# A change to a kernel

A Trainium2 kernel in raw Bass. Each change is traced through the code before it is run; then its result is given, and at the end why.

## The inputs

From the reference program:

~~~python
D_MODEL = 1024
BATCH = 1
SEQ = 1024
DEPTH = 2
DEC_BATCH = 8
DEC_SEQ = 4
PAST_LEN = 2048
PAGE_SIZE = 128
N_A_LAYERS = DEPTH // 2
N_B_LAYERS = DEPTH - N_A_LAYERS
SSM_GROUP = 16
SSM_GROUPS = D_MODEL // SSM_GROUP
SSM_STATE = 64
DT_MIN = 1e-3
DT_MAX = 1e-1
HEAD_DIM = 64
HEADS_PER_BRANCH = D_MODEL // HEAD_DIM
KV_HEADS_PER_BRANCH = 4
Q_PER_KV = HEADS_PER_BRANCH // KV_HEADS_PER_BRANCH
BRANCHES = ((128, 1), (512, 4), (2048, 16))
N_BRANCH = len(BRANCHES)
Q_WIDTH = N_BRANCH * HEADS_PER_BRANCH * HEAD_DIM
KV_WIDTH = N_BRANCH * 2 * KV_HEADS_PER_BRANCH * HEAD_DIM
ATTN_OUT = HEADS_PER_BRANCH * HEAD_DIM
D_FF = 4 * D_MODEL
ROPE_THETA = 10000.0
NORM_EPS = 1e-6
MAX_Q_BLOCK = 128
kernel_name = "yoco_s5_dilated_swa_decode_step"
~~~

The reference program's inputs, by name, type and shape:

~~~text
x_prompt: float32 [1, 1024, 1024]
x_sample: float32 [8, 4, 1024]
cache_kv_w128: float32 [8, 128, 2, 4, 64]
cache_kv_w512: float32 [8, 512, 2, 4, 64]
cache_kv_w2048: float32 [8, 2048, 2, 4, 64]
state_ssm_re: float32 [1, 8, 64, 64]
state_ssm_im: float32 [1, 8, 64, 64]
norm_mix: float32 [2, 1024]
norm_ffn: float32 [2, 1024]
ssm_a_re: float32 [1, 64, 64]
ssm_a_im: float32 [1, 64, 64]
ssm_log_dt: float32 [1, 64]
ssm_b_re: float32 [1, 64, 64, 16]
ssm_b_im: float32 [1, 64, 64, 16]
ssm_c_re: float32 [1, 64, 16, 64]
ssm_c_im: float32 [1, 64, 16, 64]
ssm_d: float32 [1, 1024]
w_glu: float32 [1, 1024, 2048]
kv_norm: float32 [1024]
w_kv: float32 [1024, 1536]
w_q: float32 [1, 1024, 3072]
w_o: float32 [1, 1024, 1024]
w_up: float32 [2, 1024, 4096]
w_down: float32 [2, 4096, 1024]
final_norm: float32 [1024]
~~~

## The kernel

This version passes the check below. Parts that the changes do not touch are left out, as marked.

~~~python
import concourse.bass as bass
from concourse import mybir
from contextlib import ExitStack
F32 = mybir.dt.float32
F32R = mybir.dt.float32r
ACT = mybir.ActivationFunctionType
ALU = mybir.AluOpType
AX = mybir.AxisListType
D = 1024
SEQ = 1024
NS, TS = 8, 4
NSMP = NS * TS
NT = SEQ + NSMP
KT = D // 128
TG, TW = 3, NT // 3
G, PST, GC = 64, 64, 16
NQ = G // 2
L = 8
NCH = SEQ // L
# ... lines 20 to 22 left out
EPS = 1e-6
# ... lines 24 to 26 left out
H_AT = 0
# ... lines 28 to 33 left out
HIDL_AT = HIDH_AT + 4 * NT * 4
RAW_AT = HIDL_AT + 4 * NT * 4
# ... lines 36 to 45 left out
class Chain:
    def __init__(self, eng, sem, n=0):
        self.eng, self.sem, self.n = eng, sem, n
    def __call__(self, ins):
        self.n += 1
        ins.then_inc(self.sem, 1)
# ... lines 52 to 61 left out
        self.ps = ctx.enter_context(nc.psum_tensor("PS", [128, 8, 512], F32))
# ... lines 63 to 80 left out
    def at(self, name, shape, dt, offset):
        return self.nc.alloc_sbuf_tensor_at(name, shape, dt, offset=self.base + offset)
    def dram(self, name, shape):
        return self.nc.dram_tensor(name, shape, F32).ap()
class Ahead:
# ... lines 86 to 89 left out
    def load(self, sp, slot=None):
        for at, dst, src in self.loads:
            if slot is None or at == slot:
                sp.dma_start(dst, src).then_inc(self.w_in[at], 16)
    def hi(self, act, slot=None):
        for s in range(2) if slot is None else (slot,):
            act.wait_ge(self.w_in[s], self.per_slot)
            self.nc.scalar.activation(self.m.wh[:, s, :], self.m.raw[:, s, :], ACT.Copy).then_inc(self.w_hi, 1)
    def lo(self, dve, slot=None):
        for s in range(2) if slot is None else (slot,):
            dve.wait_ge(self.w_hi, s + 1)
            self.nc.vector.tensor_tensor(self.m.wl[:, s, :], self.m.raw[:, s, :], f32(self.m.wh[:, s, :]),
                                         ALU.subtract).then_inc(self.w_lo, 1)
# ... lines 103 to 105 left out
class Norm:
    def __init__(self, nc, m, gain, at, frees=0, sums=0):
# ... lines 108 to 110 left out
        self.x_free, self.x_hi, self.x_lo, self.squared, self.gathered, self.parts, self.summed, self.mean, self.final = m.norm_signals
# ... lines 112 to 116 left out
    def hi(self, act, k):
        scale = 1.0 if self.gain is None else self.m.gain[:, self.gain, k:k + 1]
        self.nc.scalar.activation(self.m.xh[:, k, :], self.m.h[:, k, :], ACT.Copy, scale=scale).then_inc(self.x_hi, 1)
    def lo(self, dve, k):
        m = self.m
        dve.wait_ge(self.x_hi, self.at8 + k + 1)
        if self.gain is None:
            ins = self.nc.vector.tensor_tensor(m.xl[:, k, :], m.h[:, k, :], f32(m.xh[:, k, :]), ALU.subtract)
        else:
            ins = self.nc.vector.scalar_tensor_tensor(out=m.xl[:, k, :], in0=m.h[:, k, :], scalar=m.gain[:, self.gain, k:k + 1],
                                                      in1=f32(m.xh[:, k, :]), op0=ALU.mult, op1=ALU.subtract)
        ins.then_inc(self.x_lo, 1)
# ... lines 129 to 141 left out
    def split_sum(self, dve):
# ... lines 143 to 145 left out
        self.nc.vector.tensor_tensor(self.sqr[:, 1, :], self.sq[:, 1, :], f32(self.sqr[:, 0, :]), ALU.subtract).then_inc(self.parts, 1)
    def sum_up(self, pe, outs):
        pe.wait_ge(self.parts, self.at2 + 2)
        for out, lo in outs:
# ... lines 150 to 152 left out
        mm.then_inc(self.summed, 1)
# ... lines 154 to 177 left out
def mlp_phase(nc, m, block, phase, ahead, norm, free, w_up, w_down, tail):
# ... lines 179 to 181 left out
    sig = Signals(m, phase)
# ... lines 183 to 209 left out
    def _(act):
        def split_hi(c, j):
            act.wait_ge(w_in[j % 2], 16 * (2 * c + j // 2) + 16)
            nc.scalar.activation(m.wh[:, j % 2, :], m.raw[:, j % 2, :], ACT.Copy).then_inc(w_hi, 1)
# ... lines 214 to 232 left out
    def _(dve):
        def split_lo(c, j):
            dve.wait_ge(w_hi, 4 * c + j + 1)
            nc.vector.tensor_tensor(m.wl[:, j % 2, :], m.raw[:, j % 2, :], f32(m.wh[:, j % 2, :]),
                                    ALU.subtract).then_inc(w_lo, 1)
        def mean(part):
            dve.wait_ge(norm.summed, norm.sums + part + 1)
            if part == 0:
                ins = nc.vector.tensor_scalar(m.rs[:, 0:SEQ].rearrange("p (b n) -> p b n", b=2), m.ps[:, 6:8, :], 1.0 / D, EPS,
                                              ALU.mult, ALU.add)
            else:
                ins = nc.vector.tensor_scalar(m.rs[:, SEQ:NT], m.ps[:, 6, 0:NSMP], 1.0 / D, EPS, ALU.mult, ALU.add)
            ins.then_inc(norm.mean, 1)
        norm.split_sum(dve)
        def body(c):
            first = isinstance(c, int) and c == 0
            for j in range(4):
                if j < 2:
                    for i in (2 * j, 2 * j + 1):
# ... lines 252 to 258 left out
                        nc.vector.tensor_tensor(m.hidl[:, i, :], m.tmp[:, 1, :], f32(m.hidh[:, i, :]),
                                                ALU.subtract).then_inc(hid_lo, 1)
# ... lines 261 to 337 left out
    sig = Signals(m, phase)
# ... lines 339 to 341 left out
def mix_product_phase(nc, m, block, phase, w, gated, ahead, norm, w_next, before=None, ready=None):
    NB = KT if gated else KT // 2
    sig = Signals(m, phase)
# ... lines 345 to 373 left out
    def _(act):
        def split_hi(b2, s):
            act.wait_ge(w_in[s], per_load * b2 + per_load)
            nc.scalar.activation(m.wh[:, s, :], m.raw[:, s, :], ACT.Copy).then_inc(w_hi, 1)
# ... lines 378 to 403 left out
    def _(dve):
        def split_lo(n, s):
            dve.wait_ge(w_hi, n + 1)
            nc.vector.tensor_tensor(m.wl[:, s, :], m.raw[:, s, :], f32(m.wh[:, s, :]),
                                    ALU.subtract).then_inc(w_lo, 1)
# ... lines 409 to 496 left out
SEG = 8
NSEG = NCH // SEG
# ... lines 499 to 502 left out
class S5Mem:
    def __init__(self, m):
        at = m.at
# ... lines 506 to 512 left out
        self.urs = at("URS", [NS, (G + 2) * TS * GC], F32, XS_AT)
        self.xs = at("XS", [128, NCH + 1, 2, NQ], F32, XS_AT)
        self.bblk = at("BBLK", [128, NQ, 2, 32], F32, RAW_AT)
        self.ksb = at("KSB", [128, KT, 128], F32, RAW_AT + 8192)
        self.ysr = at("YSR", [128, KT, TS, 32], F32, XR_AT)
        self.stmp = at("STMP", [128, 2, NS, NQ], F32, WT_AT)
        self.u2 = at("U2", [128, G * UC + 24], F32, U2_AT)
        self.sxt = at("SXT", [NS, TS, D], F32, RAW_AT)
        self.cst = at("CST", [128, 2, 8, PST], F32, XS_AT + 16896)
        self.braw = at("BRAW", [128, 2, NQ, GC], F32, XS_AT + 20992)
        self.arow = at("AROW", [NQ, 3, 128], F32, XS_AT + 25088)
        self.dgr = at("DGR", [NQ, 2, 32], F32, XS_AT + 26624)
        self.ldt = at("LDT", [NQ, 2], F32, XS_AT + 26880)
        self.h0r = at("H0R", [128, 2, 2, 128], F32, XS_AT + 27136)
        self.grow = at("GROW", [1, 2, NQ * GC], F32, XS_AT + 29184)
        self.grows = at("GROWS", [48, 128], F32, XS_AT + 33280)
        self.xr = [at("XR", [128, 2, 512], F32, XR_AT), at("XR2", [128, 2, 512], F32, RAW_AT + 12288)]
        self.pt = at("PT", [128, 2, SEG, NQ], F32, XR_AT + 4096)
        self.strow = at("STROW", [128, 6, 128], F32, XR_AT)
        self.gs = at("GS", [128, KT, NSMP], F32, GS_AT)
        self.pw = at("PW", [128, 2, 9, NQ], F32, PW_AT)
        self.cri = at("CRI", [128, 2, NQ, GC], F32, CRI_AT)
        self.lam = at("LAM", [128, 2, 2, NQ], F32, LAM_AT)
# ... lines 536 to 544 stand in the diff
        self.pa = at("PA", [128, 1024], F32, H_AT + 12288)
        self.pb = at("PB", [128, 1024], F32, H_AT + 16384)
        self.bb = at("BB", [128, 2, NQ, GC], F32, H_AT + 20480)
        self.junk = at("JUNK", [128, 2, D], F32, H_AT + 24576)
        self.one = at("ONE", [1, 64], F32, H_AT + 32768)
        self.dgmask = at("DGMASK", [32, GC], F32, H_AT + 33024)
    def xr_of(self, u):
        return self.xr[u % 4 // 2][:, u % 2]
    def states(self, lo):
        return self.xs[:, lo:lo + NCH].rearrange("p (s i) a q -> p s i a q", i=SEG)
# ... lines 555 to 558 left out
def bc(ap, axis, n):
    v = ap.unsqueeze(axis)
    shape = list(v.shape)
    shape[axis] = n
    return v.to_broadcast(shape)
class S5:
    def __init__(self, nc, m, s):
        sig = Signals(m, "s5")
# ... lines 567 to 570 left out
        self.dt_row, self.row_t, self.h_t, self.c_t, self.gb_t, self.step_v, self.act_v, self.c_kept, self.params = (
            sig(n) for n in ("dt_row", "row_t", "h_t", "c_t", "gb_t", "step_v", "act_v", "c_kept", "params"))
        self.sq_smp, self.local, self.carried, self.k_out = (sig(n) for n in ("sq_smp", "local", "carried", "k_out"))
        self.squared, self.rs_step, self.root, self.u_rows, self.u_smp, self.u_zero, self.b_zero = (
            sig(n) for n in ("squared", "rs_step", "root", "u_rows", "u_smp", "u_zero", "b_zero"))
        self.u_turned, self.u_kept, self.s_turned, self.us_kept, self.et_ready, self.et_turned, self.e_kept = (
            sig(n) for n in ("u_turned", "u_kept", "s_turned", "us_kept", "et_ready", "et_turned", "e_kept"))
        self.inc_done, self.inc_kept, self.w_ready, self.t_zero = (sig(n) for n in ("inc_done", "inc_kept", "w_ready", "t_zero"))
        self.xr_in = [sig(f"xr_in{b}") for b in range(4)]
# ... lines 580 to 586 stand in the diff
        pe.wait_ge(self.gelu, 2 * k + 2)
        for t in range(L):
            mm = self.nc.tensor.transpose(self.m.ps[:, 2 * (k % 3) + t // 4, 128 * (t % 4):128 * (t % 4) + 128], self.s.y1[:, k, t, :], self.m.ident[:])
        mm.then_inc(self.y_turned, 1)
def s5_phase(nc, m, block, s, f, a, outs, ahead):
    ps = m.ps
    S = lambda i: s.scr[:, i, :]
    xp = a["x_prompt"][0].rearrange("(p t) d -> p t d", p=128)
    xs_rows = a["x_sample"].rearrange("n t d -> (n t) d")
    UNITS = 2 * (L + 1)
    OWN_KEPT = range(3, KT - 1)
    def unit(u):
        return u % (L + 1), 1 - u // (L + 1)
    def h_rows(u):
        return 128 if unit(u)[0] < L else NSMP
    def set_of(x):
        return slice(TS, TS + L) if x else slice(0, TS)
    def bank4(lo, n):
        return ps[:, lo:lo + n, :].rearrange("p b n -> p (b n)")
    def y_view(k, r):
        return s.y1[:, k].rearrange("p t (x r c) -> p r x t c", r=2, c=GC)[:, r]
    @block.sync
    def _(sp):
        sp.dma_start(m.ident[:], a["c_ident"]).then_inc(f.ident_in, 16)
        for i, n in enumerate(("re", "im")):
            sp.dma_start(s.arow[:, i, :], a["ssm_a_" + n][0].rearrange("(q r) p -> q (r p)", r=2)).then_inc(f.row_in, 16)
        sp.dma_start(s.ldt[:], a["ssm_log_dt"][0].rearrange("(q r) -> q r", r=2)).then_inc(f.row_in, 16)
        for i, n in enumerate(("ssm_d", "norm_mix")):
            sp.dma_start(s.dgr[:, i, :], a[n][0].rearrange("(q x) -> q x", x=32)).then_inc(f.row_in, 16)
        sp.dma_start(s.sxt[:], a["x_sample"]).then_inc(f.smp_in, 16)
        for t in range(L):
            sp.dma_start(s.xt[:, t, :], xp[:, t, :]).then_inc(f.x_in[t // 2], 16)
        sp.wait_ge(f.t_zero, 1)
        sp.wait_ge(f.k_kept, 4)
        tv = s.t[:].rearrange("p (m x r) n -> p m x r n", x=4, r=2)
        for t in range(L):
# ... lines 623 to 630 stand in the diff
            sp.dma_start(outs[8 + i].rearrange("a b (q r) p -> (a b q) (r p)", r=2), s.strow[0:NQ, i, :]).then_inc(f.st_out, 16)
            ov = outs[10 + i].rearrange("a n (q r) p -> (a n q) (r p)", r=2)
            for j in range(2):
                sp.dma_start(ov[128 * j:128 * j + 128, :], s.strow[:, 2 + 2 * i + j, :]).then_inc(f.st_out, 16)
        sp.wait_ge(f.st_out, 96)
    @block.gpsimd
    def _(pool):
        pool.dma_start(s.grow[:], a["norm_mix"][0:1].rearrange("l (q r c) -> l r q c", r=2, c=GC)).then_inc(f.g_in, 16)
        for i, n in enumerate(("re", "im")):
            pool.dma_start(s.braw[:, i], a["ssm_b_" + n][0].rearrange("(q r) p c -> (r p) q c", r=2)).then_inc(f.b_in, 16)
        for i, n in enumerate(("re", "im")):
            pool.dma_start(s.cst[:, i], a["ssm_c_" + n][0].rearrange("(b g) c p -> (g c) b p", g=8)).then_inc(f.c_in, 16)
        for i, n in enumerate(("re", "im")):
            hv = a["state_ssm_" + n][0].rearrange("n (q r) p -> (n q) (r p)", r=2)
            pool.dma_start(s.h0r[:, i], hv.rearrange("(j x) y -> x j y", j=2)).then_inc(f.h_in, 16)
        for i, n in enumerate(("norm_mix", "norm_ffn")):
# ... lines 647 to 649 left out
        step = Chain(pool, f.rs_step)
        for x in range(2):
# ... lines 652 to 654 left out
            else:
                pool.wait_ge(f.squared, L)
# ... lines 657 to 665 left out
        pool.wait_ge(f.u_rows, L)
# ... lines 667 to 669 left out
        def load_x(u):
            t, half = unit(u)
            src = xp[:, t, :] if t < L else xs_rows
            pool.dma_start(s.xr_of(u)[0:h_rows(u), :], src[:, 512 * half:512 * half + 512]).then_inc(f.xr_in[u % 4], 16)
# ... lines 674 to 676 left out
        pool.wait_ge(f.inc_done, NQ)
        nc.gpsimd.memset(s.t[:], 0.0).then_inc(f.t_zero, 1)
        pool.wait_ge(f.t_zero, 1)
        pool.wait_ge(f.inc_kept, NQ // 2)
        lam4 = [bc(s.pw[:, i, 4, :], 1, NS) for i in range(2)]
        for i, op in enumerate((ALU.subtract, ALU.add)):
# ... lines 683 to 685 left out
            ins = nc.gpsimd.tensor_tensor(s.sx[:, i], s.sx[:, i], s.stmp[:, 0], ALU.add)
            if i == 0:
                step(ins)
        ins.then_inc(f.s_state, 1)
        for u in range(4, UNITS):
            pool.wait_ge(f.h_turned, u - 3)
            load_x(u)
    @block.scalar
    def _(act):
# ... lines 695 to 717 left out
        def keep_e(ch):
            act.wait_ge(f.et_turned, ch + 1)
            nc.scalar.activation(s.e[:, 4 * ch:4 * ch + 4].rearrange("p q i s -> p (q i s)"), bank4(6, 2), ACT.Copy).then_inc(f.e_kept, 1)
        def keep_u(b):
            act.wait_ge(f.u_turned, b + 1)
            nc.scalar.activation(s.u2v()[:, 4 * b:4 * b + 4, 0:NCH], ps[:, b % 4, :].rearrange("p (g j) -> p g j", j=NCH),
                                 ACT.Copy).then_inc(f.u_kept, 1)
        def keep_sample():
# ... lines 726 to 730 left out
            nc.scalar.activation(s.u2v()[0:64, G - 1, NCH + NS:UC], ps[0:64, 5, 0:NS], ACT.Copy).then_inc(f.us_kept, 1)
        def keep_increments(p):
# ... lines 733 to 736 left out
            nc.scalar.activation(s.sx[:, :, :, 2 * p:2 * p + 2].rearrange("p i n q -> p n i q"), v[:, NCH:NCH + NS],
                                 ACT.Copy).then_inc(f.inc_kept, 1)
# ... lines 739 to 751 left out
        for r, half in enumerate((slice(0, 64), slice(64, 128))):
            for i in range(2):
                src = ps[half, 2 + 2 * i:4 + 2 * i, :].rearrange("p b (q r c) -> p (b q) r c", r=2, c=GC)[:, :, r, :]
                nc.scalar.activation(s.cri[half, i], src, ACT.Copy, scale=-1.0 if i else 1.0).then_inc(f.c_kept, 1)
        act.wait_ge(f.h_t, 1)
        nc.scalar.activation(s.h0[:].rearrange("p i n q -> p (i n q)"), ps[:, 1, :], ACT.Copy)
        nc.scalar.activation(m.gain[:].rearrange("p a k -> p (a k)")[:, 0:48], ps[:, 7, 0:48], ACT.Copy).then_inc(f.c_kept, 1)
# ... lines 759 to 768 left out
        act.wait_ge(f.u_rows, L)
# ... lines 770 to 773 left out
            if ch == 0:
                keep_sample()
        for p in range(16):
            keep_increments(p)
        for b in range(4):
            act.wait_ge(f.k_done, b + 1)
            nc.scalar.activation(s.ksb[:, 2 * b:2 * b + 2].rearrange("p m n -> p (m n)"),
                                 ps[:, 4 + b % 2, 0:256], ACT.Copy).then_inc(f.k_kept, 1)
# ... lines 782 to 806 stand in the diff
                                 ps[:, 6 + r, :].rearrange("p (k t c) -> p k t c", k=KT, c=GC),
                                 ACT.Gelu_apprx_tanh).then_inc(f.ys_rows, 1)
        act.wait_ge(f.ys_turned, 1)
        nc.scalar.activation(s.gs[:].rearrange("p k (n t) -> p k t n", t=TS),
                             bank4(6, 2).rearrange("p (k t x) -> p k t x", k=KT, t=TS)[:, :, :, 0:NS], ACT.Copy).then_inc(f.ys_kept, 1)
        ahead.hi(act, 0)
        act.wait_ge(f.ys_kept, 1)
        for k in range(KT + 1):
            if k == 6:
                ahead.hi(act, 1)
            if k < KT:
                for r in range(2):
                    if k in OWN_KEPT:
                        act.wait_ge(f.summed, 2 * (k - OWN_KEPT[0]) + r + 1)
                        src = y_view(k, r)
                    else:
                        act.wait_ge(f.y_done, k + 1)
                        src = ps[:, 2 * (k % 3) + r, :].rearrange("p (x t c) -> p x t c", x=4, c=GC)
                    nc.scalar.activation(y_view(k, r), src, ACT.Gelu_apprx_tanh).then_inc(f.gelu, 1)
            if k:
                act.wait_ge(f.y_turned, k)
                nc.scalar.activation(m.xh[:, k - 1, SEQ:NT], s.gs[:, k - 1], ACT.Copy)
                nc.scalar.activation(m.xh[:, k - 1, 0:SEQ], bank4(2 * ((k - 1) % 3), 2), ACT.Copy).then_inc(f.x_hi, 1)
    @block.vector
    def _(dve):
        step = Chain(dve, f.step_v)
# ... lines 833 to 846 left out
        nc.vector.tensor_tensor(s.dgmask[:], m.ident[0:32, 0:GC], m.ident[0:32, GC:2 * GC], ALU.add).then_inc(f.set0, 1)
# ... lines 848 to 855 left out
        for part in PI_PARTS:
# ... lines 857 to 910 left out
        def make_e(ch):
            qs = slice(4 * ch, 4 * ch + 4)
# ... lines 913 to 915 left out
            for i, (x, y, op) in enumerate(((0, 1, ALU.subtract), (1, 0, ALU.add))):
# ... lines 917 to 920 left out
                ins = nc.vector.tensor_tensor(s.et[:, ch % 2, :, i], v(s.pa), v(s.pb), op)
                if i == 0:
                    step(ins)
            ins.then_inc(f.et_ready, 1)
# ... lines 925 to 928 left out
        for r in range(2):
            half = slice(64 * r, 64 * r + 64)
            nc.vector.tensor_copy(s.bblk[half, :, :, 16 * r:16 * r + 16], s.bb[half].rearrange("p i q c -> p q i c")).then_inc(f.params, 1)
        dve.wait_ge(f.c_kept, 5)
        dve.wait_ge(f.u_turned, 16)
        for ch in range(4):
            qs = slice(8 * ch, 8 * ch + 8)
            v = lambda ap: ap[:].rearrange("p (q t c) -> p q t c", q=8, t=L)
            pv = [bc(s.pw[:, i, 1:9, qs].rearrange("p t q -> p q t"), 3, GC) for i in range(2)]
            cr, nci = (bc(s.cri[:, i, qs, :], 2, L) for i in range(2))
            for i, (x, z, op) in enumerate(((cr, nci, ALU.add), (nci, cr, ALU.subtract))):
                nc.vector.tensor_tensor(v(s.pa), pv[0], x, ALU.mult)
                step(nc.vector.tensor_tensor(v(s.pb), pv[1], z, ALU.mult))
                ins = nc.vector.tensor_tensor(s.w[:, qs, i], v(s.pa), v(s.pb), op)
                if i == 0:
                    step(ins)
            ins.then_inc(f.w_ready, 1)
            dve.wait_ge(f.w_ready, ch + 1)
        for i in range(2):
            nc.vector.tensor_copy(s.pt[:, i, 0, :], s.pw[:, i, 8, :])
            nc.vector.tensor_copy(s.lam[:, 0, i], s.pw[:, 0, 8, :])
        nc.vector.tensor_copy(s.lam[:, 1, 0], s.pw[:, 1, 8, :])
        step(nc.vector.tensor_scalar(s.lam[:, 1, 1], s.pw[:, 1, 8, :], -1.0, None, ALU.mult))
# ... lines 952 to 963 stand in the diff
            lam = bc(s.lam[:].rearrange("p b a q -> p b (a q)"), 1, NSEG)
            step(nc.vector.tensor_tensor(tt[:].rearrange("p s b a q -> p s b (a q)"), lam, x, ALU.mult))
            step(nc.vector.tensor_tensor(after[:, :, i], after[:, :, i], tt[:, :, 0], ALU.add))
            ins = nc.vector.tensor_tensor(after[:, :, i], after[:, :, i], tt[:, :, 1, ::-1], ALU.add)
            if i < SEG - 1:
                step(ins)
        ins.then_inc(f.local, 1)
        dve.wait_ge(f.local, 1)
        dve.wait_ge(f.s_state, 1)
        for j in range(SEG, NCH, SEG):
            step(nc.vector.tensor_tensor(s.ct[:], s.lam_seg[:], bc(s.xs[:, j], 1, 2), ALU.mult))
            step(nc.vector.tensor_tensor(s.xs[:, j + SEG], s.xs[:, j + SEG], s.ct[:, 0], ALU.add))
            ins = nc.vector.tensor_tensor(s.xs[:, j + SEG], s.xs[:, j + SEG], s.ct[:, 1, ::-1], ALU.add)
            if j < NCH - SEG:
                step(ins)
        ins.then_inc(f.carried, 1)
        def keep_states():
            dve.wait_ge(f.st_t, 1)
            dve.wait_ge(f.h_kept, UNITS)
            nc.vector.tensor_copy(s.strow[0:NQ, 0:2, :].rearrange("p i n -> p (i n)"), ps[0:NQ, 6, 0:256])
            nc.vector.tensor_copy(s.strow[:, 2:6, :].rearrange("p i n -> p (i n)"), ps[:, 7, :]).then_inc(f.st_kept, 1)
        def low(k):
            dve.wait_ge(f.x_hi, k + 1)
            nc.vector.tensor_tensor(m.xl[:, k, SEQ:NT], s.gs[:, k], f32(m.xh[:, k, SEQ:NT]), ALU.subtract)
            nc.vector.tensor_tensor(m.xl[:, k, 0:SEQ], bank4(2 * (k % 3), 2), f32(m.xh[:, k, 0:SEQ]), ALU.subtract).then_inc(f.x_lo, 1)
            if k == 3:
                ahead.lo(dve, 0)
        def sum_own(k):
            dve.wait_ge(f.y_done, k + 1)
            for r in range(2):
                v = ps[:, 2 * (k % 3) + r, :].rearrange("p (x t c) -> p x t c", x=4, c=GC)
                nc.vector.tensor_tensor(y_view(k, r), v, y_view(k, r), ALU.add).then_inc(f.summed, 1)
# ... lines 996 to 1023 stand in the diff
    @block.tensor
    def _(pe):
        tr = nc.tensor.transpose
        pe.wait_ge(f.ident_in, 16)
        pe.wait_ge(f.dt_row, 1)
        for i in range(3):
            tr(ps[:, 0, 32 * i:32 * i + 32], s.arow[:, i, :], m.ident[0:NQ, 0:NQ])
        tr(ps[0:32, 0, 96:128], s.dgr[:, 0, :], m.ident[0:NQ, 0:NQ]).then_inc(f.row_t, 1)
# ... lines 1032 to 1059 left out
        def turn_u(b):
            if b == 0:
                pe.wait_ge(f.u_rows, L)
# ... lines 1063 to 1097 left out
        pe.wait_ge(f.params, 2)
        for b in range(4):
            pe.wait_ge(f.w_ready, b + 1)
            if b >= 2:
                pe.wait_ge(f.k_kept, b - 1)
            for mq in range(2 * b, 2 * b + 2):
# ... lines 1104 to 1112 left out
                for i in range(2):
                    for x in range(4):
                        q = 4 * mq + x
                        mm = nc.tensor.matmul(out[x][:, GC:128], s.bblk[:, q, i, :], s.w[:, q, i, 0:L - 1, :].rearrange("p t c -> p (t c)"),
                                              start=(i == 0), stop=(i == 1))
            mm.then_inc(f.k_done, 1)
        def sample_out(k, x, r, n):
            return ps[32 * x:32 * x + n, 6 + r, 64 * k:64 * k + 64]
        def turn_x(u):
            n = h_rows(u)
            pe.wait_ge(f.xr_in[u % 4], 16 * (u // 4 + 1))
            if u >= 4:
                pe.wait_ge(f.h_kept, u - 3)
            else:
                pe.wait_ge(f.inc_kept, NQ // 2)
            for k in range(4):
                mm = tr(ps[:, u % 4, 128 * k:128 * k + n], s.xr_of(u)[0:n, 128 * k:128 * k + 128], m.ident[0:n, 0:n])
            mm.then_inc(f.h_turned, 1)
        def take_u(k):
            if k in OWN_KEPT:
                if k - 3 in OWN_KEPT:
                    pe.wait_ge(f.own_kept, 2 * (k - 3 - OWN_KEPT[0]) + 2)
            elif k > 3:
                pe.wait_ge(f.x_lo, k - 2)
            for j in range(8):
                g = 8 * k + j
# ... lines 1139 to 1148 stand in the diff
                for x in range(4):
                    g = 8 * k + 2 * x + r
# ... lines 1151 to 1159 stand in the diff
                    for x in range(4):
                        half, q = slice(64 * r, 64 * r + 64), 4 * k + x
# ... lines 1162 to 1168 stand in the diff
        for k in range(KT):
            for t in range(TS):
                for x in range(4):
                    rows = slice(32 * x, 32 * x + 32)
                    c = 128 * (k % 4) + 32 * t
                    mm = nc.tensor.matmul(ps[rows, 6 + k // 4, c:c + 32], s.ysr[rows, k, t, :], m.ident[rows, rows],
                                          start=True, stop=True)
        mm.then_inc(f.ys_turned, 1)
        pe.wait_ge(f.carried, 1)
        pe.wait_ge(f.s_state, 1)
        pe.wait_ge(f.ys_kept, 1)
        for i in range(2):
            tr(ps[0:NQ, 6, 128 * i:128 * i + 128], s.xs[:, NCH, i, :], m.ident[:])
            for j in range(2):
                mm = tr(ps[:, 7, 128 * (2 * i + j):128 * (2 * i + j) + 128],
# ... lines 1184 to 1190 stand in the diff
                for i in range(2):
                    for r in range(2):
                        half, q = slice(64 * r, 64 * r + 64), 4 * k + x
                        mm = nc.tensor.matmul(ps[:, 2 * (k % 3) + r, 128 * x:128 * x + 128], s.xs[half, 0:NCH, i, q],
                                              s.w[half, q, i].rearrange("p t c -> p (t c)"),
                                              start=(k in OWN_KEPT and x == 0 and i == 0), stop=(x == 3 and i == 1))
            mm.then_inc(f.y_done, 1)
            if k:
                f.turn_y(pe, k - 1)
                if k + 1 < KT and k + 1 not in OWN_KEPT and k + 1 > 2:
# ... lines 1201 to 1207 left out
class AttnMem:
    def __init__(self, m):
        at = m.at
        self.qt = at("QT", [128, 2, 2, SEQ], F32, H_AT)
        self.pts = at("PTS", [128, 2, 4, 256], F32, H_AT + 16384)
# ... lines 1213 to 1231 left out
        self.qs = at("QS", [128, 3, 8, NSMP], F32, TOP_AT + 768)
# ... lines 1233 to 1236 left out
        self.cc = at("CC", [128, 10, NTT, 4], F32, TOP_AT + 9728)
# ... lines 1238 to 1305 left out
class ColTiles:
# ... lines 1307 to 1327 left out
    def hi(self, act, c):
        act.wait_ge(self.w_g, c + 1)
        self.nc.scalar.activation(self.s.wh[:, c % 2], self.s.raw[:, c % 2], ACT.Copy).then_inc(self.w_hi, 1)
    def lo(self, dve, c):
        dve.wait_ge(self.w_hi, c + 1)
        self.nc.vector.tensor_tensor(self.s.wl[:, c % 2], self.s.raw[:, c % 2], f32(self.s.wh[:, c % 2]),
                                     ALU.subtract).then_inc(self.w_lo, 1)
# ... lines 1335 to 1371 left out
class Mixing:
# ... lines 1373 to 1375 left out
        sig = Signals(m, "mi")
# ... lines 1377 to 1379 left out
        self.ex, self.exd, self.step, self.made, self.turned, self.kept = (sig(n) for n in ("ex", "exd", "step", "made", "turned", "kept"))
# ... lines 1381 to 1422 left out
    def part(self, g, b, x):
        return self.s.ml[:, g, 2, :, x, :] if b == 2 else self.s.ml3[:, b, :, x, :]
    def dve_maxima(self, dve, g):
        nc, cc = self.nc, self.s.cc
# ... lines 1427 to 1431 left out
        step = Chain(dve, self.step, 6 * g)
        step(nc.vector.tensor_tensor(cc[:, 0], self.part(g, 0, 0), self.part(g, 1, 0), ALU.min))
        step(nc.vector.tensor_tensor(cc[:, 0], cc[:, 0], self.part(g, 2, 0), ALU.min))
        for b in range(3):
            ins = nc.vector.tensor_tensor(cc[:, 1 + b], cc[:, 0], self.part(g, b, 0), ALU.subtract)
        ins.then_inc(self.ex, 1)
    def act_exp(self, act, g):
        act.wait_ge(self.ex, g + 1)
        self.nc.scalar.activation(self.s.cc[:, 4:7], self.s.cc[:, 1:4], ACT.Exp).then_inc(self.exd, 1)
    def dve_weights(self, dve, g):
        nc, cc = self.nc, self.s.cc
        dve.wait_ge(self.exd, g + 1)
        step = Chain(dve, self.step, 6 * g + 2)
        for b in range(3):
            ins = nc.vector.tensor_tensor(cc[:, 7 + b], cc[:, 4 + b], self.part(g, b, 1), ALU.mult)
# ... lines 1447 to 1452 left out
        for b in range(3):
            ins = nc.vector.tensor_tensor(self.s.cout[:, b].rearrange("p h t -> p t h"), cc[:, 4 + b], cc[:, 7], ALU.mult)
        ins.then_inc(self.made, 1)
# ... lines 1456 to 1458 left out
    def act_keep(self, act, g, src):
        if g:
            act.wait_ge(self.ct_out, 16 * g)
        self.nc.scalar.activation(self.s.ct[:], src, ACT.Copy).then_inc(self.kept, 1)
# ... lines 1463 to 1486 left out
    def act_rows(self, act, g):
# ... lines 1488 to 1490 left out
        self.nc.scalar.activation(self.s.cr[:], self.s.cr_raw[:], ACT.Copy).then_inc(self.row_hi, 1)
    def dve_choice(self, dve):
        nc, s, ident = self.nc, self.s, self.m.ident
        for r in (slice(0, 32), slice(32, 64)):
            c = r.start
            nc.vector.tensor_tensor(s.sel1[r, :], ident[r, c:c + 12], ident[r, c + 12:c + 24], ALU.add).then_inc(self.sel_made, 1)
            ins = nc.vector.tensor_tensor_reduce(out=s.junk[r, :], in0=ident[r, c + 12:c + 24], in1=ident[r, c + 12:c + 24], scale=-1.0,
                                                 scalar=0.0, op0=ALU.mult, op1=ALU.add, accum_out=s.low_rows[r, 0:1])
            ins.then_inc(self.sel_made, 1)
# ... lines 1500 to 1578 left out
        elif x in (14, 15, 19):
            self.dve_weigh(dve, w, (14, 15, 19).index(x))
        elif x in (16, 20):
            self.dve_add(dve, w, (x - 12) // 4)
        elif x in (23, 24, 28):
            self.dve_weigh(dve, w + 1, (23, 24, 28).index(x))
        elif x in (25, 29):
            self.dve_add(dve, w + 1, (x - 21) // 4)
class SampleKeys:
    def __init__(self, nc, m, s):
        sig = Signals(m, "sk")
# ... lines 1590 to 1606 left out
        ps = self.m.ps
# ... lines 1608 to 1622 left out
    def keep_act(self, act, c):
        act.wait_ge(self.turned, c + 1)
        dst, src = self.place(c)
        self.nc.scalar.activation(dst, src, ACT.Copy).then_inc(self.kept[0], 1)
# ... lines 1627 to 1633 left out
    def put_queries(self, dve, pair, kl, r):
# ... lines 1635 to 1637 left out
        for b in range(3):
            for hh in range(2):
                ins = self.nc.vector.tensor_copy(s.qbl[64 * kl:64 * kl + 64, b, pair, :, h0 + 2 * hh].rearrange("p (t n) -> p t n", t=TS),
                                                 s.qs[64 * r:64 * r + 64, b, q0 + hh, :].rearrange("p (n t) -> p t n", t=TS))
        ins.then_inc(self.qb_ready, 1)
def attention_phase(nc, m, block, s, a, outs, w, norm, mlp, mix, keys_s):
    ps = m.ps
# ... lines 1645 to 1655 left out
    sig = Signals(m, "at")
# ... lines 1657 to 1694 left out
    def _(pool):
        def kv_out(n, kind):
# ... lines 1697 to 1700 left out
            if kind == "vt":
                pool.wait_ge(kept, N_IT * n + 7)
                for t in kept_tiles(b):
                    for dst, part in tile_rows(outs[2 + b][0][:, 1].rearrange("t h e -> t (h e)")[:, e], b, t, first):
                        pool.dma_start(dst, s.v[part, n % 3, t, :]).then_inc(v_st, 16)
            elif kind == "kt":
                pool.wait_ge(kept, N_IT * n + 11)
                for i, t in enumerate(kept_tiles(b)):
                    for dst, part in tile_rows(outs[2 + b][0][:, 0].rearrange("t h e -> t (h e)")[:, e], b, t, first):
                        pool.dma_start(dst, s.kout[part, i, :]).then_inc(k_st, 16)
# ... lines 1711 to 1739 left out
    def _(act):
        def keep(i):
# ... lines 1742 to 1744 left out
            if kind == "vt":
# ... lines 1746 to 1748 left out
                nc.scalar.activation(s.v[:, n % 3].rearrange("p t e -> p (t e)"), ps[:, i % 3, :], ACT.Copy).then_inc(kept, 1)
            elif kind == "kt":
# ... lines 1751 to 1753 left out
                nc.scalar.activation(s.kout[:].rearrange("p t e -> p (t e)")[:, 0:w_], ps[:, i % 3, 0:w_], ACT.Copy).then_inc(kept, 1)
            elif kind == "st":
# ... lines 1756 to 1760 left out
                nc.scalar.activation(s.sout[:], ps[0:32, i % 3, 0:64], ACT.Copy).then_inc(kept, 1)
            else:
# ... lines 1763 to 1767 left out
                nc.scalar.activation(s.qa[:, c % 2, lo:lo + k], ps[:, i % 3, 0:k], ACT.Copy).then_inc(kept, 1)
# ... lines 1769 to 1773 left out
        def exps(u):
# ... lines 1775 to 1777 left out
            for r in range(4):
                p = s.ssb[:, u % 2, r, 0:k]
                ins = nc.scalar.activation(p, p, ACT.Exp, scale=0.125, bias=s.ml[:, g, b, t, 0, r:r + 1],
                                           accum_out=s.ml[:, g, b, t, 1, r:r + 1])
            ins.then_inc(expd, 1)
        def keep_p(u):
# ... lines 1784 to 1788 left out
            nc.scalar.activation(s.pts[:, u % 2, 0:2, 0:k], ps[:, 5, :].rearrange("p (r n) -> p r n", r=2)[:, :, 0:k],
                                 ACT.Copy).then_inc(p_kept0, 1)
        def keep_o(u):
# ... lines 1792 to 1794 left out
            nc.scalar.activation(s.ot[:, u % RO].rearrange("p j q -> p (j q)"), ps[:, 7, 0:256], ACT.Copy).then_inc(o_kept, 1)
# ... lines 1796 to 1823 left out
    def _(dve):
# ... lines 1825 to 1835 left out
        def turn_by(c, part):
# ... lines 1837 to 1842 left out
            else:
# ... lines 1844 to 1847 left out
                nc.vector.tensor_tensor(s.qs[:, b, 7], qa[:, SEQ:NT], qb[:, SEQ:NT], ALU.add).then_inc(roped, 1)
# ... lines 1849 to 1860 left out
        def rotate(c):
# ... lines 1862 to 1877 left out
            if kind:
                nc.vector.tensor_tensor(by_tile(s.qt[:, n % 2, kind - 1], b, 1), xa, xb, ALU.add)
                nc.vector.tensor_tensor(s.qs[:, b, 2 * g + kind - 1], qa[:, SEQ:NT], qb[:, SEQ:NT], ALU.add).then_inc(roped, 1)
# ... lines 1881 to 1921 left out
        dve.wait_ge(norm.summed, norm.sums + 1)
# ... lines 1923 to 1954 left out
    def _(pe):
# ... lines 1956 to 1999 left out
        def score(u):
# ... lines 2001 to 2007 left out
            for r in range(4):
                half = slice(64 * (r % 2), 64 * (r % 2) + 64)
# ... lines 2010 to 2060 left out
def sample_phase(nc, m, block, s, a, mix, wo, keys_s):
    ps = m.ps
    sig = Signals(m, "sm")
# ... lines 2064 to 2137 left out
    def _(act):
# ... lines 2139 to 2145 left out
        def keep_o(u):
# ... lines 2147 to 2149 left out
            nc.scalar.activation(s.osb[:, u % 2, :], ps[:, 6 if u < 7 else 3, 0:256], ACT.Copy).then_inc(kept_o, 1)
        act.wait_ge(new_made, 1)
        nc.scalar.activation(s.snt[:, 0:16 * NSMP], ps[0:96, 4, :], ACT.Copy).then_inc(new_kept, 1)
        mix.act_rows(act, 2)
        for u in range(8):
# ... lines 2155 to 2171 left out
            nc.scalar.activation(s.spt[0:96, u % 2, 3, :], ps[0:96, 5, 384:512], ACT.Copy).then_inc(kept_p, 1)
# ... lines 2173 to 2185 left out
        for k in range(KT):
# ... lines 2187 to 2190 left out
            nc.scalar.activation(m.xl[:, k, 0:SEQ], result(k), ACT.Copy).then_inc(x_hi, 1)
# ... lines 2192 to 2194 left out
        nc.scalar.activation(m.xl[:, :, SEQ:NT], s.at_s[:], ACT.Copy).then_inc(s_hi, 1)
        wo.hi(act, 1)
    @block.vector
    def _(dve):
        dve.wait_ge(s.scores, N_STEPS)
        dve.wait_ge(s.pv, N_STEPS)
        def place(u):
            g, t = u // 4, u % 4
            dve.wait_ge(picked, u + 1)
            for e in range(2):
                src = ps[64 * e:64 * e + 64, 6:8, :].rearrange("p b c -> p (b c)")[:, 256:528].rearrange("p (j c) -> p j c", j=2)
                src = src[:, :, 0:128].rearrange("p j (n h r) -> p r j n h", n=4, r=2)[:, :, :, :, 2 * e:2 * e + 2]
                for r in range(2):
                    dst = s.at_s[64 * r:64 * r + 64].rearrange("p (j e k) (n t) -> p e t j n k", j=2, e=2, t=TS)
                    ins = nc.vector.tensor_copy(dst[:, e, t, :, 4 * g:4 * g + 4, :], src[:, r])
            ins.then_inc(placed, 1)
        def low(k):
            dve.wait_ge(x_hi, k + 1)
            nc.vector.tensor_tensor(m.xh[:, k, 0:SEQ], result(k), f32(m.xl[:, k, 0:SEQ]), ALU.subtract).then_inc(x_lo, 1)
# ... lines 2214 to 2267 left out
        nc.vector.tensor_tensor(m.xh[:, :, SEQ:NT], s.at_s[:], f32(m.xl[:, :, SEQ:NT]), ALU.subtract).then_inc(s_lo, 1)
# ... lines 2269 to 2380 left out
def final_phase(nc, m, block, outs, tail):
    ps, norm, yf = m.ps, tail.norm, tail.yf
    sig = Signals(m, "fin")
# ... lines 2384 to 2415 left out
    def _(act):
# ... lines 2417 to 2421 left out
        for t in range(9):
            n = rows(t)
            act.wait_ge(turned, t + 1)
            nc.scalar.activation(yr[0:n, t, 0:512], ps[0:n, 2 * (t % 3), :], ACT.Copy, scale=fs[0:n, 5, t:t + 1]).then_inc(kept0, 1)
    @block.vector
    def _(dve):
        step = Chain(dve, f_step)
# ... lines 2429 to 2457 left out
        s5, at = S5Mem(m), AttnMem(m)
# ... lines 2459 to 2523 left out
~~~

## The check

Each version is built for the chip and then run in the instruction-level simulator with its race detector on. The run must end, and the outputs must be finite and agree with the reference within bounds. A version can fail by a data race, a semaphore race, a deadlock, NaN or inf, wrong values, a read of memory that it has not written, or a refusal by the build. The simulator fills memory that was never written with NaN and refuses most reads of bytes that still belong to an earlier tile.

## Change 1, to the kernel above

~~~diff
--- before.py
+++ after.py
@@ -536,9 +536,9 @@
         self.sx = at("SX", [128, 2, NS, NQ], F32, SX_AT)
         self.rsq = at("RSQ", [128, 4, TS + L], F32, RSQ_AT)
         self.lam_seg = at("LAM_SEG", [128, 2, 2, NQ], F32, SMALL_AT + 1312)
-        self.xtmp = at("XTMP", [128, NSEG, 2, 2, NQ], F32, H_AT + 4096)
+        self.xtmp = at("XTMP", [128, NSEG, 2, 2, NQ], F32, RAW_AT)
         self.ct = at("CT", [128, 2, 2, NQ], F32, WT_AT)
-        self.cc = [at(f"C{i}", [128, NSEG - 1, SEG // 2, NQ // 2], F32, RAW_AT + 8192 + 4096 * i) for i in range(2)]
+        self.cc = [at(f"C{i}", [128, NSEG - 1, SEG - 1, NQ // 4], F32, RAW_AT + 8192 + 4096 * i) for i in range(2)]
         self.h0 = at("H0", [128, 2, NS, NQ], F32, SMALL_AT + 1824)
         self.scr = at("SCR", [128, 32, NQ], F32, H_AT)
         self.et = at("ET", [128, 2, 4, 2, L, GC], F32, H_AT + 4096)
@@ -580,7 +580,7 @@
         self.h_turned, self.h_kept, self.k_done, self.k_kept = (sig(n) for n in ("h_turned", "h_kept", "k_done", "k_kept"))
         self.ys_done, self.ys_rows, self.ys_turned, self.ys_kept, self.s_state = (
             sig(n) for n in ("ys_done", "ys_rows", "ys_turned", "ys_kept", "s_state"))
-        self.own_done, self.own_kept, self.summed = sig("own_done"), sig("own_kept"), sig("summed")
+        self.own_done, self.own_kept, self.summed, self.tables = sig("own_done"), sig("own_kept"), sig("summed"), sig("tables")
         self.scanned, self.st_t, self.st_kept, self.st_out, self.y_done, self.gelu, self.y_turned, self.x_hi, self.x_lo = (
             sig(n) for n in ("scanned", "st_t", "st_kept", "st_out", "y_done", "gelu", "y_turned", "x_hi", "x_lo"))
     def turn_y(self, pe, k):
@@ -623,8 +623,9 @@
             for x in range(4):
                 sp.dma_start(tv[GC * t:GC * t + GC, :, x, 0, GC * t:128],
                              s.ksb[32 * x:32 * x + 16, :, 0:128 - GC * t]).then_inc(f.k_out, 16)
+        sp.wait_ge(f.local, 1)
         ahead.load(sp, 0)
-        sp.wait_ge(f.scanned, 2)
+        sp.wait_ge(f.scanned, 4)
         ahead.load(sp, 1)
         sp.wait_ge(f.st_kept, 1)
         for i in range(2):
@@ -782,25 +783,30 @@
         act.wait_ge(f.t_zero, 1)
         act.wait_ge(f.k_kept, 4)
         tv = s.t[:].rearrange("p (m x r) n -> p m x r n", x=4, r=2)
+        def keep_h(u):
+            t, half = unit(u)
+            if u == 0:
+                act.wait_ge(f.params, 2)
+                act.wait_ge(f.w_ready, 4)
+            if u == UNITS // 2:
+                act.wait_ge(f.tables, 1)
+            act.wait_ge(f.h_turned, u + 1)
+            n = h_rows(u)
+            nc.scalar.activation(m.h[:, 4 * half:4 * half + 4, 128 * t:128 * t + n],
+                                 ps[:, u % 4, :].rearrange("p (k c) -> p k c", k=4)[:, :, 0:n], ACT.Copy).then_inc(f.h_kept, 1)
         for t in range(L):
             for x in range(4):
                 act.dma_start(tv[GC * t:GC * t + GC, :, x, 1, GC * t:128],
                               s.ksb[32 * x + 16:32 * x + 32, :, 0:128 - GC * t]).then_inc(f.k_out, 16)
-        act.wait_ge(f.params, 2)
-        act.wait_ge(f.w_ready, 4)
-        for u in range(UNITS):
-            t, half = unit(u)
-            if u == UNITS // 2:
-                for k in OWN_KEPT:
-                    act.wait_ge(f.own_done, k - OWN_KEPT[0] + 1)
-                    for r in range(2):
-                        nc.scalar.activation(y_view(k, r), ps[:, 2 * (k % 3) + r, :].rearrange("p (x t c) -> p x t c", x=4, c=GC),
-                                             ACT.Copy).then_inc(f.own_kept, 1)
-                act.wait_ge(f.local, 1)
-            act.wait_ge(f.h_turned, u + 1)
-            n = h_rows(u)
-            nc.scalar.activation(m.h[:, 4 * half:4 * half + 4, 128 * t:128 * t + n],
-                                 ps[:, u % 4, :].rearrange("p (k c) -> p k c", k=4)[:, :, 0:n], ACT.Copy).then_inc(f.h_kept, 1)
+            for u in range(2 * t, 2 * t + 2):
+                keep_h(u)
+        for u in range(2 * L, UNITS):
+            keep_h(u)
+        for k in OWN_KEPT:
+            act.wait_ge(f.own_done, k - OWN_KEPT[0] + 1)
+            for r in range(2):
+                nc.scalar.activation(y_view(k, r), ps[:, 2 * (k % 3) + r, :].rearrange("p (x t c) -> p x t c", x=4, c=GC),
+                                     ACT.Copy).then_inc(f.own_kept, 1)
         act.wait_ge(f.ys_done, 1)
         for r in range(2):
             nc.scalar.activation(s.ysr[:, :, :, GC * r:GC * r + GC],
@@ -952,12 +958,13 @@
         for n in (1, 2, 4):
             powers(s.pt, 0, n)
         for i in range(2):
-            nc.vector.tensor_copy(s.lam_seg[:, 0, i], s.pt[:, 0, SEG - 1, :])
+            nc.vector.tensor_copy(s.lam_seg[:, 0, i], s.pt[:, 0, SEG - 1, :]).then_inc(f.tables, 1)
         nc.vector.tensor_copy(s.lam_seg[:, 1, 0], s.pt[:, 1, SEG - 1, :])
         step(nc.vector.tensor_scalar(s.lam_seg[:, 1, 1], s.pt[:, 1, SEG - 1, :], -1.0, None, ALU.mult))
         dve.wait_ge(f.s_turned, 1)
         step(nc.vector.memset(s.xs[:, 0], 0.0))
         dve.wait_ge(f.inc_kept, NQ // 2)
+        dve.wait_ge(f.k_done, 4)
         after, tt = s.states(1), s.xtmp
         for i in range(1, SEG):
             x = bc(after[:, :, i - 1].rearrange("p s a q -> p s (a q)"), 2, 2)
@@ -996,28 +1003,32 @@
         dve.wait_ge(f.carried, 1)
         dve.wait_ge(f.k_out, 1024)
         dve.wait_ge(f.h_turned, UNITS)
-        for half in range(2):
-            qs = slice(NQ // 2 * half, NQ // 2 * half + NQ // 2)
-            for part, (lo, n) in enumerate(((0, SEG // 2), (SEG // 2, SEG // 2 - 1))):
-                c0, c1 = (s.cc[j][:, :, 0:n] for j in range(2))
-                carry = [bc(s.states(0)[:, 1:NSEG, 0, j, qs], 2, n) for j in range(2)]
-                pw = [bc(s.pt[:, j, lo:lo + n, qs], 1, NSEG - 1) for j in range(2)]
-                for j, op in enumerate((ALU.subtract, ALU.add)):
-                    x = after[:, 1:NSEG, lo:lo + n, j, qs]
-                    nc.vector.tensor_tensor(c0, carry[0], pw[j], ALU.mult)
-                    step(nc.vector.tensor_tensor(c1, carry[1], pw[1 - j], ALU.mult))
-                    step(nc.vector.tensor_tensor(x, x, c0, ALU.add))
-                    ins = nc.vector.tensor_tensor(x, x, c1, op)
-                    if part and j:
-                        ins.then_inc(f.scanned, 1)
-                        dve.wait_ge(f.scanned, half + 1)
-                    else:
-                        step(ins)
-                    if half and not part and not j:
-                        keep_states()
-                    if half and part and not j:
-                        low(0)
-        for k in range(1, KT):
+        n = SEG - 1
+        for part in range(4):
+            qs = slice(NQ // 4 * part, NQ // 4 * part + NQ // 4)
+            carry = [bc(s.states(0)[:, 1:NSEG, 0, j, qs], 2, n) for j in range(2)]
+            pw = [bc(s.pt[:, j, 0:n, qs], 1, NSEG - 1) for j in range(2)]
+            for j, op in enumerate((ALU.subtract, ALU.add)):
+                x = after[:, 1:NSEG, 0:n, j, qs]
+                nc.vector.tensor_tensor(s.cc[0][:], carry[0], pw[j], ALU.mult)
+                step(nc.vector.tensor_tensor(s.cc[1][:], carry[1], pw[1 - j], ALU.mult))
+                step(nc.vector.tensor_tensor(x, x, s.cc[0][:], ALU.add))
+                ins = nc.vector.tensor_tensor(x, x, s.cc[1][:], op)
+                if j:
+                    ins.then_inc(f.scanned, 1)
+                    dve.wait_ge(f.scanned, part + 1)
+                else:
+                    step(ins)
+                if (part, j) == (1, 0):
+                    keep_states()
+                elif (part, j) == (2, 0):
+                    low(0)
+                elif (part, j) == (2, 1):
+                    low(1)
+                elif (part, j) == (3, 0):
+                    low(2)
+                    sum_own(3)
+        for k in range(3, KT):
             if k + 1 in OWN_KEPT:
                 sum_own(k + 1)
             low(k)
@@ -1139,10 +1150,10 @@
                 mm = nc.tensor.matmul(ps[:, 2 * (k % 3) + j % 2, 128 * (j // 2):128 * (j // 2) + 128], s.u2_of(g, 0, NCH), s.t[:, g, :],
                                       start=(j < 2), stop=(k in OWN_KEPT and j >= 6))
             return mm
-        for u in range(UNITS // 2):
+        for u in range(UNITS):
             turn_x(u)
         pe.wait_ge(f.k_out, 1024)
-        pe.wait_ge(f.h_kept, UNITS // 2)
+        pe.wait_ge(f.h_kept, UNITS)
         pe.wait_ge(f.k_kept, 4)
         for k in range(KT):
             for r in range(2):
@@ -1151,9 +1162,6 @@
                     nc.tensor.matmul(sample_out(k, x, r, 32), s.u2_of(g, NCH + NS, 32), s.t[:, g, 0:64], start=(k == 0), stop=False)
         for k in OWN_KEPT:
             take_u(k).then_inc(f.own_done, 1)
-        pe.wait_ge(f.own_kept, 2 * len(OWN_KEPT))
-        for u in range(UNITS // 2, UNITS):
-            turn_x(u)
         for k in range(KT):
             for i in range(2):
                 for r in range(2):
@@ -1162,7 +1170,7 @@
                         mm = nc.tensor.matmul(sample_out(k, x, r, NS), s.h0[half, i, :, q], s.w[half, q, i, 0:TS, :].rearrange("p t c -> p (t c)"),
                                          start=False, stop=(k == KT - 1 and i == 1))
         mm.then_inc(f.ys_done, 1)
-        pe.wait_ge(f.h_kept, UNITS)
+        pe.wait_ge(f.own_kept, 2 * len(OWN_KEPT))
         for k in range(3):
             take_u(k)
         pe.wait_ge(f.ys_rows, 2)
@@ -1184,7 +1192,7 @@
                         s.sx[:, i, 4 * j:4 * j + 4, :].rearrange("p n q -> p (n q)"), m.ident[:])
         mm.then_inc(f.st_t, 1)
         for k in range(KT):
-            pe.wait_ge(f.scanned, k // 4 + 1)
+            pe.wait_ge(f.scanned, k // 2 + 1)
             if k in OWN_KEPT:
                 pe.wait_ge(f.x_lo, k - 2)
             for x in range(4):
~~~

### Trace

1. The hunks, in order.
 - XTMP moves from `H_AT + 4096` to `RAW_AT`. C0/C1 become [128, 15, 7, 8].
 - A new semaphore `tables`.
 - SP waits `f.local` ≥ 1 before `ahead.load(sp, 0)`, and `f.scanned` ≥ 4 (was 2) before slot 1.
 - ACT: `keep_h` is interleaved with the T DMAs. Unit 9 waits `tables` instead of `local`, and the own-kept copies come after all 18 units.
 - DVE: both `lam_seg[:, 0, i]` copies increment `tables`; a `k_done` ≥ 4 wait precedes the segment scan.
 - DVE: the carry fix-up runs in four quarters of 8 q, with `keep_states`, `low(0..2)` and `sum_own(3)` placed inside; the tail loop starts at k = 3.
 - PE: all 18 `turn_x` come first, then `h_kept` ≥ 18. The `own_kept` ≥ 8 wait moves before `take_u(0..2)`. The product loop waits `scanned` ≥ k // 2 + 1.

2. XTMP at RAW_AT. NSEG = 128 / 8 = 16, so it holds 16·2·2·32·4 = 8192 bytes per partition. BBLK is 32·2·32·4 = 8192 bytes at the same place. Could the scan overwrite BBLK while the K matmuls read it? `dve.wait_ge(f.k_done, 4)` stands before the first xtmp write, and `mm.then_inc(f.k_done, 1)` sits on the last matmul of each of the four b. The Trainium skill states that matmuls complete in program order, so count 4 covers all reads of BBLK. At the other end, `sp.wait_ge(f.local, 1)` holds the slot 0 load until the last scan add, which is the last reader of xtmp.

3. C0/C1: 15·7·8·4 = 3360 bytes, inside the 4096 spacing. C0 lies over KSB (8·128·4 = 4096 bytes at +8192), C1 over XR2 at +12288. Their first writes follow `dve.wait_ge(f.k_out, 1024)` and `dve.wait_ge(f.h_turned, UNITS)`. The DMAs are 8·4 on each of two queues, 64·16 = 1024, so the full count means every KSB read has landed. The last load into XR2 has been consumed once `h_turned` is 18. Slot 1 then waits `scanned` 4, after the last cc read.

4. The H region. Removing ACT's `local` wait: what did it protect? Units 9 to 17 write m.h k = 0..3, H_AT to +16896, where XTMP used to lie along with SCR, ET, PA and the start of PB. XTMP has left. PA and PB end with `w_ready` 4, which `keep_h(0)` waits for. `keep_e` makes ACT itself wait for `et_turned`. The first `tables` increment follows `powers` on the in-order Vector queue, and that copy reads `s.pt`; the body of `powers` is left out. The wait for 1 is met by the first of two increments of one engine in one order, so it is not ambiguous.

5. PSUM banks after the PE move. `turn_x` uses banks 0 to 3; units from 4 on wait `h_kept` u − 3. `take_u(3)` writes banks 0, 1, `take_u(4)` banks 2, 3, `take_u(5)` banks 4, 5. `h_kept` ≥ 18 empties banks 0–3 and `k_kept` ≥ 4 empties 4, 5. `take_u(6)` waits `own_kept` 2. `take_u(0..2)` reuses all six banks after `own_kept` 8. No overlap is left there.

6. Can the front half stall? ACT's `keep_h(9)` needs `tables`, which DVE gives before its `s_turned` wait and with no need of later PE work. PE turns units without needing `k_out`; ACT issues the last T DMAs after `keep_h(13)`, which needs only `h_turned` 14. Pool reloads on `h_turned` u − 3. All of these advance. `keep_states` at (1, 0) waits `st_t`, reached through `ys_kept` and `carried`, neither of which needs `scanned`.

7. Shapes and arithmetic of the quarters: carry [128, 15, 8] is broadcast to [128, 15, 7, 8], pw [128, 7, 8] to the same, and x is `after[:, 1:16, 0:7, j, qs]`. Indices 8s+1 to 8s+7 are corrected, and the carries at 8s are untouched. PE product k uses q = 4k..4k+3, so k = 0, 1 need quarter 0, k = 2, 3 quarter 1; `k // 2 + 1` agrees with this.

8. Next the late handshake between DVE, ACT and PE, run by hand. ACT's loop: in iteration k it does the two gelus for k, and only then, `if k:`, waits `y_turned` k and increments `x_hi`. So `x_hi` reaches k only after gelu(k) was issued.
 - `low(0)` at (2, 0): waits `x_hi` 1. ACT iteration 1 needs `y_done` 2, PE needs `scanned` 1. DVE has already made `scanned` 2. It passes.
 - `low(1)` at (2, 1): waits `x_hi` 2. ACT iteration 2 needs `y_done` 3, PE k = 2 needs `scanned` 2. It passes.
 - `low(2)` at (3, 0): `dve.wait_ge(f.x_hi, k + 1)` asks for `x_hi` 3, thus ACT iteration 3.

9. ACT iteration 3: 3 is in `OWN_KEPT = range(3, KT - 1)`, so before its gelus it runs `act.wait_ge(f.summed, 2 * (k - OWN_KEPT[0]) + r + 1)`, value 1 for r = 0. Who increments `f.summed`? In the printed S5 code only `sum_own`, on DVE. Does DVE run `sum_own(3)` before it blocks? The new branch reads
 `elif (part, j) == (3, 0): low(2)` and then `sum_own(3)`.
 So `low(2)` comes first. DVE waits for `x_hi` 3; ACT cannot give it until `summed` is 1; DVE would raise `summed` only after `low(2)`. This is a two-engine cycle.

10. Is there another way out? The removed loop began at k = 1, and at k = 2 it ran `if k + 1 in OWN_KEPT: sum_own(k + 1)` ahead of `low(k)`, giving `sum_own(3)` and then `low(2)`. The new code reversed just this pair; the remaining loop from k = 3 keeps `sum_own(4)` before `low(3)`. PE gives no help: at k = 3 it passes `scanned` 2 and `x_lo` 1, makes `y_done` 4, then `turn_y(2)` waits `gelu` 6, which is satisfied by gelus 0..2, so `y_turned` reaches 3. ACT is still held in front of that wait by `summed`. `norm.summed` comes from `m.norm_signals`, another semaphore from `f.summed`.

11. PE after that: at k = 4 it waits `scanned` 3, which is met, and `x_lo` 2, given by `low(1)`. It makes `y_done` 5, then `turn_y(3)` needs `gelu` 8 and stalls. SP waits for `scanned` 4 until slot 1 can load; DVE raises that only after (3, 1). So the other engines stall behind the same cycle.

12. Weighing: the moved buffers and banks are each closed by a printed wait, and no race was found in front of this point. The cycle does not depend on timing: every schedule reaches `low(2)` before `sum_own(3)`. The forecast is a deadlock, DVE on `x_hi` ≥ 3 and ACT on `summed` ≥ 1.

Verdict before the run: it deadlocks (chance of passing: 3 in 100).

### Result

The version deadlocked.

~~~text
DeadlockException: Deadlock detected!
simulate(): machine quiescent with 41 timeline(s) still parked — deadlock:
  core 0 I-1149: parked on SemWait { wait: SyncWait { sync_type: semaphore, id: 172, ant_name: Some("s5_x_hi"), wait_mode: sem_ge_imm, wait_value: Some(3), wait_reg: None }, receive_overhead_ns: 7 }
  core 0 I-232: parked on SemWait { wait: SyncWait { sync_type: semaphore, id: 165, ant_name: Some("s5_scanned"), wait_mode: sem_ge_imm, wait_value: Some(4), wait_reg: None }, receive_overhead_ns: 0 }
  core 0 I-2395: parked on SemWait { wait: SyncWait { sync_type: semaphore, id: 170, ant_name: Some("s5_gelu"), wait_mode: sem_ge_imm, wait_value: Some(8), wait_reg: None }, receive_overhead_ns: 29 }
[cut]
~~~

## Trying a fix

Step 9 found it: `s5_x_hi` ≥ 3 is DVE inside `low(2)`, ahead of `sum_own(3)`. `s5_scanned` ≥ 4 is SP and `s5_gelu` ≥ 8 is PE, both held behind, as step 11 says. The cut message omits ACT's wait.

~~~diff
--- before.py
+++ after.py
@@ -1027,6 +1027,6 @@
                     low(1)
                 elif (part, j) == (3, 0):
+                    sum_own(3)
                     low(2)
-                    sum_own(3)
         for k in range(3, KT):
             if k + 1 in OWN_KEPT:
~~~

`sum_own(3)` needs `y_done` 4, which PE reaches with `scanned` 2 and `x_lo` 1, both already given. It raises `summed` to 2, so ACT can supply `x_hi` 3 for `low(2)`. The tail already runs `sum_own(4)` before `low(3)`. The remaining risk is a fault that the deadlock hid: `low(1)` and `low(2)` write XL before the last quarter, and some offsets are left out. No count changes, so a pass is likely. Chance of passing: 90 in 100.

The patched version passed the check.

The pass confirms that the exchange breaks the cycle; it was not run on a chip. The patch cures the fault and gives up no part of the change; its hunks passed only together. The forecast's "`low(1)` and `low(2)` write XL before the last quarter" is half false: `low(2)` stands inside that quarter, at (3, 0). The printed loop from k = 3 already has the right order, so nothing else needs mending.

## Why change 1 failed

The rule, from the code and the message: an increment may not stand behind a wait that depends on it. Before the change the removed loop kept it: at k = 2, `if k + 1 in OWN_KEPT: sum_own(k + 1)` stood ahead of `low(k)`. A chip would likely hang too, since the Trainium skill names unsatisfiable semaphore waits as a cause of hangs; the failing version was not run there.

The trace in hindsight. The forecast was right. Step 9 decided it, with the removed loop in step 10 as confirmation.

The pass of the patched version shows, for the simulator, no fault behind the deadlock in what steps 2 to 7 examined: XTMP over BBLK, C0 and C1 over KSB and XR2, the dropped `local` wait on ACT, and the banks after the PE move. It settles none of them for a chip. Step 4's remark on `powers` rested on a left-out body.

To carry over. When calls holding waits and increments are moved between an engine's other steps, check that each increment by the waiting engine on which the awaited count depends, directly or through other engines, stands ahead of that wait in that engine's order, here `sum_own(3)` ahead of `low(2)`.
